# A change to a kernel

A Trainium2 kernel in raw Bass. Each change is traced through the code before it is run; then its result is given, and at the end why.

## The inputs

From the reference program:

~~~python
D_MODEL = 1024
BATCH = 1
SEQ = 512
DEPTH = 2
N_MEM = 256
EPS = 1e-6
HEAD_DIM = 128
RET_HEADS = D_MODEL // (2 * HEAD_DIM)
RET_DK = HEAD_DIM
RET_DV = HEAD_DIM
RET_CHUNK = 128
ROPE_BASE = 10000.0
HG_HEADS = D_MODEL // (2 * HEAD_DIM)
HG_DK = HEAD_DIM
HG_DV = HEAD_DIM
HG_CHUNK = 64
F_FLOOR = 1e-6
DSA_HEADS = D_MODEL // HEAD_DIM
DSA_HD = HEAD_DIM
DSA_BRANCHES = ((128, 1), (512, 4), (2048, 16))
DSA_BLOCK = 128
REL_BUCKETS = 32
REL_MAX_DIST = 2048
XA_HEADS = 4
XA_HD = D_MODEL // XA_HEADS
D_FF = ((8 * D_MODEL // 3 + 127) // 128) * 128
CONV_W = 3
N_EVEN = (DEPTH + 1) // 2
N_ODD = DEPTH // 2
EV_SIZES = (RET_HEADS * RET_DK, RET_HEADS * RET_DK, RET_HEADS * RET_DV, RET_HEADS * RET_DV,
            HG_HEADS * HG_DK, HG_HEADS * HG_DK, HG_HEADS * HG_DV, HG_HEADS * HG_DV)
EV_IN = sum(EV_SIZES)
EV_OUT = RET_HEADS * RET_DV + HG_HEADS * HG_DV
OD_IN = 3 * DSA_HEADS * DSA_HD
OD_OUT = DSA_HEADS * DSA_HD
CTX_LEN = 256
GRID_W = 64
A_GROUPS = 4
def setup_inputs(seed=0):
    out = dict(first_inputs(seed))
    for name, value in second_inputs(seed + 1).items():
        if name != "x":
            out[name + "_2"] = value
    return out
def setup_inputs(seed=0):
    import zlib
    import numpy as np
    out = dict(_drawn_inputs(seed))
    spreads = {}
    factors = {'ev_ret_norm_g': 4.965,
     'ev_hg_norm_g': 4.69,
     'od_q_norm_g': 8.0,
     'od_k_norm_g': 8.0,
     'xa_norm_g': 8.0,
     'xa_mem_norm_g': 8.0,
     'xa_q_norm_g': 8.0,
     'xa_k_norm_g': 8.0,
     'ffn_conv_b': 6.347,
     'norm_mix_w_2': 3.115,
     'norm_ffn_w_2': 3.083,
     'ab_sgu_norm_w_2': 8.0,
     'ab_sgu_b_2': 8.0,
     'ab_rel_bias_2': 8.0,
     'cd_decay_w_fwd_2': 4.219,
     'cd_decay_b_fwd_2': 22.373,
     'cd_decay_w_bwd_2': 3.999,
     'cd_decay_b_bwd_2': 22.876,
     'cd_head_norm_w_2': 8.0}
    for name, (base, spread) in spreads.items():
        noise = np.random.default_rng([zlib.crc32(name.encode()), seed]).standard_normal(out[name].shape)
        drawn = base * np.exp(spread * noise) if base else spread * noise
        out[name] = jnp.asarray(drawn.astype(out[name].dtype))
    for name, factor in factors.items():
        out[name] = (out[name] * factor).astype(out[name].dtype)
    return out
~~~

## The kernel

This version passes the check below. Parts that the changes do not touch are left out, as marked.

~~~python
from contextlib import ExitStack
import numpy as np
import concourse.bass as bass
from concourse import mybir
F32 = mybir.dt.float32
F32R = mybir.dt.float32r
I32 = mybir.dt.int32
ALU = mybir.AluOpType
ACT = mybir.ActivationFunctionType
AX = mybir.AxisListType
P = 128
D = 1024
KD = D // P
SEQ = 512
SIDE = 256
TX = SEQ // P
TS = SIDE // P
TALL = TX + TS
ALL = SEQ + SIDE
# ... lines 20 to 23 left out
RING = 2
SLOT = 2048
BCOLS = SLOT // KD
KQ = 4
BANK = 512
ARENA = 20480
GRID_W = 64
N_BUCKETS = 32
WIN = 14
HEADS8 = 8
CHUNK = 64
# ... lines 35 to 62 left out
    mult = ((delta >= 0) & (delta <= 128)).astype(int) + ((delta >= 0) & (delta % 4 == 0)) + (
        (delta >= 0) & (delta % 16 == 0))
# ... lines 65 to 103 left out
    plan, at = {}, 0
# ... lines 105 to 108 left out
class Kernel:
    def __init__(self, nc, ctx, ins, out):
        self.nc, self.ins, self.out = nc, ins, out
        sb = lambda n, s, dt=F32: ctx.enter_context(nc.sbuf_tensor(n, s, dt))
        self.X = sb("X", [P, TALL, D])
# ... lines 114 to 130 left out
        self.ident, self.flip, self.flip64 = (self.perms[:, i * P:(i + 1) * P] for i in range(3))
        self.ones = sb("ones_sb", [P, P])
        self.stat = sb("stat", [P, 64])
# ... lines 134 to 138 left out
        self.ps = ctx.enter_context(nc.psum_tensor("ps", [P, 8, BANK], F32))
        self.landed = [ctx.enter_context(nc.semaphore(f"weights_landed_{i}")) for i in range(RING + 2)]
        self.chunks, self.issued = [], 0
        self.slot_of, self.before_in_slot, self.last_in_slot, self.turn = [], [], {}, 0
# ... lines 143 to 147 left out
        self.block = ctx.enter_context(nc.Block())
# ... lines 149 to 161 left out
    def add_chunk(self, kt, cols, srcs, place=None):
# ... lines 163 to 174 left out
        kt, cols, _ = self.chunks[i]
        return slots[:, i % n, 0:kt * cols].rearrange("p (k n) -> p k n", k=kt)
    def raw_chunk(self, i):
        kt, cols, _ = self.chunks[i]
        s = self.slot_of[i]
        at = ARENA - (s - RING + 1) * SLOT
# ... lines 181 to 198 left out
        kt = self.chunks[c][0]
# ... lines 200 to 226 left out
    def join(self, eng, *engines, entry=None):
        entry = self.entry if entry is None else entry
        for e in engines:
            for mark in entry.get(e, ()):
                eng.wait_ge(*mark)
        for mark, seen in self.loads:
            if eng not in seen:
                eng.wait_ge(*mark)
                seen.append(eng)
# ... lines 236 to 255 left out
    def up(self, by):
        self.total += by
        if self.engine != "dma":
            self.k.latest[self.lane][self.engine] = (self.handle, self.total)
        return self.handle, by
# ... lines 261 to 270 left out
        engine, what = name.split(":")
# ... lines 272 to 289 left out
    def up(self, by):
        return self.shared.up(by)
# ... lines 292 to 294 left out
        self.at = {e: 0.0 for e in self.bodies}
# ... lines 296 to 319 left out
        def _(pe):
            self.to("pe", x)
        @k.block.scalar
        def _(act):
            self.to("act", x)
        @k.block.vector
        def _(dve):
            self.to("dve", x)
# ... lines 328 to 338 left out
    I, first = k.ins, {}
    def begin(name):
        first[name] = len(k.chunks)
# ... lines 342 to 346 left out
    def by_quarters(w, kt, ks=None):
# ... lines 348 to 351 left out
    def by_rows(w, kt, a=0, b=D, ring4=False):
# ... lines 353 to 361 left out
    def mix(w, names):
        for name, c0, c1, rows in names:
            begin(name)
            by_rows(w, KD, c0, c1) if rows else by_columns(w, c0, c1)
# ... lines 366 to 400 left out
def pipeline(k, name, n, mm, evac, end, banks=tuple(range(8)), owner=None):
    owner = owner or (lambda g: "dve" if g % 2 == 0 else "act")
    nb = len(banks)
    before = lambda g, who: sum(owner(x) == who for x in range(g))
    s_mm_done, s_dve_freed, s_act_freed, s_dve_chain, s_act_chain = stage_sems(k, name, "pe:mm_done", "dve:dve_freed", "act:act_freed", "dve:dve_chain", "act:act_chain")
    block = k.block
    bank = lambda g: k.ps[:, banks[g % nb], :]
    @block.sync
    def _(sp):
        k.stream(sp, end)
    @block.tensor
    def _(pe):
        k.share("pe", 0.5 / n)
        k.join(pe, "pe", "dve", "act", "pool")
        for g in range(n):
            k.share("pe", g / n)
            if g >= nb:
                who = owner(g - nb)
                pe.wait_ge(*(s_dve_freed if who == "dve" else s_act_freed)(before(g - nb + 1, who)))
            mm(pe, g, bank(g)).then_inc(*s_mm_done.up(1))
    @block.vector
    def _(dve):
        link = Chain(dve, s_dve_chain)
        for g in range(n):
            if owner(g) == "dve":
                k.share("dve", g / n)
                dve.wait_ge(*s_mm_done(g + 1))
                evac("dve", dve, g, bank(g), link).then_inc(*s_dve_freed.up(1))
    @block.scalar
    def _(act):
        link = Chain(act, s_act_chain)
        for g in range(n):
            k.share("act", g / n)
            if owner(g) == "act":
                act.wait_ge(*s_mm_done(g + 1))
                evac("act", act, g, bank(g), link).then_inc(*s_act_freed.up(1))
# ... lines 437 to 444 left out
    block = k.block
    @block.sync
    def _(sp):
        k.stream(sp, end)
# ... lines 449 to 515 left out
def take(who, eng, dst, src, scale=1.0):
# ... lines 517 to 522 left out
    for dst, src in loads:
# ... lines 524 to 528 left out
def project_feature(k, name, first, cols, dst, tokens, act_fn=None, scale=None, loads=(), flow=True, lane=None,
# ... lines 530 to 536 left out
    before = lambda g, who: sum(owner(x) == who for x in range(g))
    nb = len(banks)
# ... lines 539 to 542 left out
    block = k.block
# ... lines 544 to 547 left out
    def _(sp):
        if loads:
            s_loaded, = stage_sems(k, name, "dma:loaded")
            begin_loads(k, sp, loads, s_loaded)
        k.stream(sp, first + n)
# ... lines 553 to 576 left out
    def take_out(who, eng, i, freed):
        for g in of[i]:
            if owner(g) == who:
                _, j, (a, b) = groups[g]
                src, m = k.ps[0:width, banks[g % nb], 0:b - a], 2 * i + j
                eng.wait_ge(*s_mm_done(g + 1))
                if act_fn:
                    eng.activation(dst(m, a, b), src, act_fn).then_inc(*freed.up(1))
                else:
                    take(who, eng, dst(m, a, b), src, scale(m) if scale else 1.0).then_inc(*freed.up(1))
# ... lines 587 to 608 left out
    def _(pe):
        for _ in pe_body(pe):
            pass
    @k.block.scalar
    def _(act):
        for _ in act_body(act):
            pass
    @k.block.vector
    def _(dve):
        for _ in dve_body(dve):
            pass
    done()
def project_rows(k, name, first, ncols, kt, tiles, evac, evac_on="both", y=None, loads=(), square=False, flow=True,
# ... lines 622 to 629 left out
    before = lambda g, who: sum(owner(x) == who for x in range(g))
    size = lambda q: min(KQ, kt - q * KQ)
    new_y = lambda i: y is not None and (i < nk or not once)
    nb = len(banks)
# ... lines 634 to 641 left out
    block = k.block
# ... lines 643 to 645 left out
    bank = lambda g: k.ps[:, banks[g % nb], :]
# ... lines 647 to 650 left out
    def _(sp):
        if loads:
            begin_loads(k, sp, loads, s_loaded)
        k.stream(sp, first + n)
# ... lines 655 to 679 left out
    def take_out(who, eng, i, link=None):
        if i % nk != nk - 1:
            return
        c = i // nk
        for x, t in enumerate(tiles):
            g = c * nt + x
            if owner(g) == who:
                eng.wait_ge(*s_used(i + 1))
                evac(who, eng, c, t, bank(g), link).then_inc(*(s_dve_freed if who == "dve" else s_act_freed).up(1))
    def high_parts(act):
# ... lines 690 to 702 left out
        if square:
            for x, t in enumerate(tiles):
# ... lines 705 to 707 left out
                act.activation(k.scratch_sb[:, 0:D], k.X[:, t, :], ACT.Square,
                               accum_out=k.stat[:, t:t + 1]).then_inc(*s_sq.up(1))
# ... lines 710 to 730 left out
def project_token(k, name, first, ncols, dst, tiles, act_fn=None, loads=(), **where):
# ... lines 732 to 738 left out
    def _(act):
        k.join(act, "pe", "dve", "act", "pool")
        act.copy(hi, src).then_inc(*s_y_hi.up(1))
    @k.block.vector
    def _(dve):
        dve.wait_ge(*s_y_hi(1))
        dve.tensor_tensor(lo, src, hi.bitcast(F32), ALU.subtract).then_inc(*s_y_lo.up(1))
    return part, s_y_lo(1)
def add_rows(k, gate):
    def evac(who, dve, c, t, bank, link):
        xs = k.X[:, t, c * BANK:(c + 1) * BANK]
        if gate:
            g, bufs = gate(t, c)
# ... lines 752 to 756 left out
def out_project_all(k, name, first, y, kt, tiles, gate=None, loads=()):
    project_rows(k, name, first, 2, kt, tiles, add_rows(k, gate), "dve", y=y, loads=loads, square=True, flow=False)
    k.squared = set(tiles)
def out_project(k, name, first, y, kt, gate=None, loads=(), early=()):
# ... lines 761 to 763 left out
    s_used, s_added, s_y_hi, s_y_lo, s_chain, s_sq = stage_sems(
# ... lines 765 to 767 left out
    block = k.block
# ... lines 769 to 772 left out
    bank = lambda c, t: k.ps[:, c * TX + t, :]
# ... lines 774 to 780 left out
    def _(sp):
        if loads:
            begin_loads(k, sp, loads, s_loaded)
        k.stream(sp, first + n)
# ... lines 785 to 847 left out
def head_norm(k, name, heads, w, dim, gain, scale_log=None, center=False, gate=None, sq=None, rr=None, ready=None,
# ... lines 849 to 852 left out
    block = k.block
    per = len(heads[0])
    bank = lambda h: k.ps[:, h % 4, 0:w]
# ... lines 856 to 945 left out
def attention(k, name, units, nk, scores, table, v_of, width, out_of, bufs, end=0):
    L, Pb, PT = bufs
    sm = lambda what, u: k.stat[:, 16 + 8 * what + u % 8:17 + 8 * what + u % 8]
    nb = lambda it: -(-nk(it) // P)
# ... lines 950 to 952 left out
    for u, (h, it) in enumerate(units):
        tot += -(-nb(it) // 4)
        ev[u] = tot
    s_scores, s_logits, s_negmax, s_exp, s_recip, s_transposed, s_pt, s_pv, s_out = stage_sems(k, name, "pe:scores", "dve:logits", "dve:negmax", "act:exp", "dve:recip", "pe:transposed", "act:pt", "pe:pv", "dve:out")
    block = k.block
    sbank = lambda u, c: k.ps[:, 2 * (u % 2) + c, :]
    @block.sync
    def _(sp):
        k.stream(sp, end)
    @block.tensor
    def _(pe):
        k.join(pe, "pe", "dve", "act", "pool")
        def do_scores(u):
            h, it = units[u]
            if u >= 2:
                pe.wait_ge(*s_logits(u - 1))
            scores(pe, h, it, [sbank(u, 0), sbank(u, 1)]).then_inc(*s_scores.up(1))
        def do_transposes(u):
            h, it = units[u]
            pe.wait_ge(*s_exp(u + 1))
            if u >= 1:
                pe.wait_ge(*s_pt(ev[u - 1]))
# ... lines 975 to 978 left out
        def do_pv(u):
            h, it = units[u]
            pe.wait_ge(*s_pt(ev[u]))
            if u >= 2:
                pe.wait_ge(*s_out(u - 1))
            for kt in range(nb(it)):
                ins = pe.matmul(k.ps[:, 6 + u % 2, 0:width], PT[:, u % 2, kt, :], v_of(h, kt),
                                start=kt == 0, stop=kt == nb(it) - 1)
            ins.then_inc(*s_pv.up(1))
# ... lines 988 to 995 left out
    def _(dve):
        def softmax_front(u):
            h, it = units[u]
            dve.wait_ge(*s_scores(u + 1))
            if u >= 2:
                dve.wait_ge(*s_exp(u - 1))
            w = nk(it)
            for a in range(0, w, BANK):
                b = min(w, a + BANK)
                src = sbank(u, a // BANK)[:, 0:b - a]
                tb = table(h, it, a, b) if table else None
                dst = L[:, u % 2, a:b]
                if tb is None:
                    ins = dve.tensor_copy(dst, src)
                elif len(tb.shape) == 3:
                    ins = dve.tensor_tensor(dst.rearrange("p (a b) -> p a b", b=tb.shape[2]),
                                            src.rearrange("p (a b) -> p a b", b=tb.shape[2]), tb, ALU.add)
                else:
                    ins = dve.tensor_tensor(dst, src, tb, ALU.add)
            ins.then_inc(*s_logits.up(1))
            dve.wait_ge(*s_logits(u + 1))
            dve.tensor_reduce(sm(0, u), L[:, u % 2, 0:w], AX.X, ALU.max,
                              negate=True).then_inc(*s_negmax.up(1))
        def take_out(u):
            h, it = units[u]
            r = sm(2, u)
            dve.wait_ge(*s_pv(u + 1))
            dve.reciprocal(r, sm(1, u)).then_inc(*s_recip.up(1))
            dve.wait_ge(*s_recip(u + 1))
            dve.tensor_scalar(out_of(h, it), k.ps[:, 6 + u % 2, 0:width], r, None, ALU.mult).then_inc(*s_out.up(1))
        for u in range(n + 4):
            if u < n:
                softmax_front(u)
            if u >= 4:
                take_out(u - 4)
    @block.scalar
    def _(act):
        def copy_pt(u):
            h, it = units[u]
            act.wait_ge(*s_transposed(u + 1))
            if u >= 2:
                act.wait_ge(*s_pv(u - 1))
            for c in range(0, nb(it), 4):
                m = min(4, nb(it) - c)
                act.copy(PT[:, u % 2, c:c + m, :],
                         k.ps[:, 4 + c // 4, 0:m * P].rearrange("p (a b) -> p a b", a=m)).then_inc(*s_pt.up(1))
        for u in range(n + 2):
            if u < n:
                h, it = units[u]
                act.wait_ge(*s_negmax(u + 1))
                if u >= 3:
                    act.wait_ge(*s_transposed(u - 2))
                if u >= 8:
                    act.wait_ge(*s_recip(u - 7))
                w = nk(it)
                act.activation(Pb[:, u % 3, 0:w], L[:, u % 2, 0:w], ACT.Exp, bias=sm(0, u),
# ... lines 1052 to 1057 stand in the diff
            ins = pe.transpose(bank[:, t * P:(t + 1) * P], O[:, t, m * P:(m + 1) * P], k.ident)
        return ins
    pipeline(k, name, nf, mm, lambda who, e, m, bank, link: take(who, e, dst(m), bank[:, 0:tiles * P]), end)
class Arena:
    def __init__(self, k, base=None):
        self.t = k.arena[:] if base is None else base
        self.at = 0
        self.size = self.t.shape[1]
    def __call__(self, *dims):
        n = int(np.prod(dims))
        v = self.t[:, self.at:self.at + n]
        self.at += n
        assert self.at <= self.size, (self.at, self.size)
# ... lines 1071 to 1075 left out
def setup(k):
    I = k.ins
    s_loaded, s_filled = stage_sems(k, "setup", "dma:loaded", "dve:filled")
    block = k.block
    @block.sync
    def _(sp):
        sp.dma_start(k.X[:, 0:TX, :], I["x"][0].rearrange("(t p) d -> p t d", p=P)).then_inc(*s_loaded.up(16))
        sp.dma_start(k.cols[:], I["cols"]).then_inc(*s_loaded.up(16))
        sp.dma_start(k.perms[:], I["ident"]).then_inc(*s_loaded.up(16))
        sp.dma_start(k.picks[0:N_BUCKETS, 0:HEADS8], I["rel_bias"]).then_inc(*s_loaded.up(16))
        sp.dma_start(k.picks[0:N_BUCKETS, HEADS8:], I["bucket"]).then_inc(*s_loaded.up(16))
        k.loading(s_loaded(80))
        k.stream(sp, 0)
    @block.vector
    def _(dve):
        dve.memset(k.ones[:], 1.0)
        dve.memset(k.stat[:], 0.0)
        dve.memset(k.eps[:, 0:1], EPS)
        dve.memset(k.eps[:, 1:2], float(np.log(SIDE ** -0.5)))
        dve.memset(k.eps[:, 2:3], float(np.log(P ** -0.5))).then_inc(*s_filled.up(1))
        dve.wait_ge(*s_filled(1))
def bias_rows(k, row):
    s_picked, s_copied, s_stored = stage_sems(k, "od_rows", "pe:picked", "dve:copied", "dma:stored")
    rb, oh = k.picks[0:N_BUCKETS, 0:HEADS8], k.picks[0:N_BUCKETS, HEADS8:]
    block = k.block
    @block.tensor
    def _(pe):
        k.join(pe, "pe", "dve", "act", "pool")
        pe.matmul(k.ps[0:8, 0, :], rb, oh[:, 0:512], start=True, stop=True)
        pe.matmul(k.ps[0:8, 1, 0:128], rb, oh[:, 512:640], start=True, stop=True).then_inc(*s_picked.up(1))
    @block.vector
    def _(dve):
        k.join(dve, "pe", "dve", "act", "pool")
        dve.wait_ge(*s_picked(1))
        dve.tensor_copy(row[:, 0:512], k.ps[0:8, 0, :])
        dve.tensor_copy(row[:, 512:640], k.ps[0:8, 1, 0:128]).then_inc(*s_copied.up(1))
    @block.sync
    def _(sp):
        sp.wait_ge(*s_copied(1))
        sp.dma_start(k.scratch, row).then_inc(*s_stored.up(16))
        k.loading(s_stored(16))
def rotary(k, name, tiles, table, bufs, banks=tuple(range(8))):
    cos, sin, rot = table[:, 0:SEQ], table[:, SEQ:2 * SEQ], table[:, 2 * SEQ:2 * SEQ + P]
    def mm(pe, g, bank):
        return pe.matmul(bank, rot, tiles[g], start=True, stop=True)
    def evac(who, dve, g, bank, link):
        x, b = tiles[g], bufs[:, g % 2, :]
# ... lines 1123 to 1126 left out
def retention_core(k, q, kk, v, decay, scs, y):
    n = 4
    s_scored, s_pv, s_decayed, s_out = stage_sems(k, "ret", "pe:scores", "pe:pv", "dve:logits", "act:out")
    block = k.block
    at = lambda j: sum(SEQ - i * P for i in range(j))
    sc = lambda h, j: scs[h % 2][:, at(j):at(j) + SEQ - j * P]
    @block.tensor
    def _(pe):
        k.share("pe", 0.02)
        k.join(pe, "pe", "dve", "act", "pool")
        def score(h):
            for j in range(TX):
                k.share("pe", (h + j / TX) / 5)
                if h:
                    pe.wait_ge(*s_decayed(4 * (h - 1) + j + 1))
                pe.matmul(k.ps[:, j, 0:SEQ - j * P], kk[:, h, j * P:(j + 1) * P], q[:, h, j * P:SEQ], start=True,
                          stop=True).then_inc(*s_scored.up(1))
        def mix(h):
            if h >= 2:
                pe.wait_ge(*s_out(h - 1))
            for j in range(TX):
                pe.wait_ge(*s_decayed(4 * h + j + 1))
                ins = pe.matmul(k.ps[:, 4 + h % 2, j * P:SEQ], v[:, j, h * P:(h + 1) * P], sc(h, j), start=j == 0,
                                stop=j == TX - 1)
            ins.then_inc(*s_pv.up(1))
# ... lines 1152 to 1159 left out
    def _(dve):
        k.join(dve, "pe", "dve", "act", "pool")
        for h in range(n):
            for j in range(TX):
                k.share("dve", (h + j / TX) / 5)
                dve.wait_ge(*s_scored(4 * h + j + 1))
                if h >= 2 and j == 0:
                    dve.wait_ge(*s_pv(h - 1))
# ... lines 1168 to 1171 left out
    def _(act):
        k.join(act, "pe", "dve", "act", "pool")
        for h in range(n):
            k.share("act", (h + 1) / 5)
            act.wait_ge(*s_pv(h + 1))
            act.copy(y[:, h], k.ps[:, 4 + h % 2, :]).then_inc(*s_out.up(1))
        k.share("act", 1)
def ap(base, offset, dims):
    return bass.AP(base.tensor, base.offset + offset, [list(base.ap[0])] + dims)
def hgrn_core(k, q, key, lf, v, y, consts, bufs):
# ... lines 1182 to 1187 left out
    s_exp, s_turned_out, s_out, s_scored, s_turned, s_kv, s_mixed, s_cleared = stage_sems(
        k, "hg", "act:hg_exp", "act:hg_turned_out", "act:hg_out", "pe:hg_scored", "pe:hg_turned", "pe:hg_kv",
        "pe:hg_mixed", "pool:hg_cleared")
    block = k.block
# ... lines 1192 to 1195 left out
    def _(pool):
        k.join(pool, "pe", "dve", "act", "pool")
        pool.memset(sc[0], 0.0)
        pool.memset(sc[1], 0.0).then_inc(*s_cleared.up(1))
    @block.tensor
    def _(pe):
        k.share("pe", 0.1)
        k.join(pe, "pe", "dve", "act", "pool")
        def score(h):
# ... lines 1205 to 1232 left out
        def mix(h):
# ... lines 1234 to 1370 left out
def hgrn_gates(k, f, key):
# ... lines 1372 to 1374 left out
    s_exp, s_sig, s_ln, s_mx, s_f, s_chain = stage_sems(k, "hg_f", "act:exp", "act:sig", "act:ln", "dve:mx", "dve:f",
                                                        "dve:chain")
    block = k.block
# ... lines 1378 to 1380 left out
    def _(act):
        k.join(act, "pe", "dve", "act", "pool")
        for h in range(n):
            act.activation(f[:, h], f[:, h], ACT.Sigmoid).then_inc(*s_sig.up(1))
        act.wait_ge(*s_mx(1))
        act.activation(k.stat[:, 40:52], k.stat[:, 40:52], ACT.Exp).then_inc(*s_exp.up(1))
        for h in range(n):
            act.wait_ge(*s_f(h + 1))
            act.activation(f[:, h], f[:, h], ACT.Ln).then_inc(*s_ln.up(1))
# ... lines 1390 to 1414 left out
    def _(act):
        k.join(act, "pe", "dve", "act", "pool")
        for dst, src in loads:
            act.dma_start(dst, src).then_inc(*s_loaded.up(16))
    k.loading(s_loaded(16 * len(loads)))
def even_mixer(k, W):
# ... lines 1421 to 1423 left out
    A, S = Arena(k), Arena(k, spare)
    side = k.X[:, TX:TALL, :].rearrange("p t d -> p (t d)")
# ... lines 1426 to 1428 left out
    at = A.at
# ... lines 1430 to 1433 left out
    A.at = at
# ... lines 1435 to 1447 left out
    rg_ready = project_feature(k, "ret_g", W["ret_g"], 512, lambda m, a, b: rg[:, m, a:b], (0, SEQ), lane=lane,
                               banks=two)
# ... lines 1450 to 1475 left out
def memory_attention(k, W, l):
    norm_transpose(k, f"xa_norm{l}", list(range(TALL)),
                   lambda p, kk: k.col(f"xa_g{l}" if p == "x" else f"mem_g{l}", kk), None, W[f"xa_q{l}"])
    A = Arena(k)
    q, mk, mv = A(KD, SEQ), A(KD, SIDE), A(TS, D)
    L, Pb, PT, sq = A(2, SIDE), A(3, SIDE), A(2, TS, P), A(4, SEQ)
    rr, rr2 = A(4, SEQ), A(4, SIDE)
    H = Arena(k, k.scratch_sb[:])
    O = H(TX, D)
# ... lines 1485 to 1502 left out
    units = [(h, it) for h in range(4) for it in range(TX)]
    def scores(pe, h, it, banks):
        for i in range(2):
            ins = pe.matmul(banks[0][:, 0:SIDE], q[:, 2 * h + i, it * P:(it + 1) * P], mk[:, 2 * h + i, :],
                            start=i == 0, stop=i == 1)
        return ins
# ... lines 1509 to 1513 left out
def conv_ffn(k, W, l):
    norm_transpose(k, f"ffn_norm{l}", list(range(TX)), lambda p, kk: k.col(f"ffn_g{l}", kk), None,
                   W[f"ffn_in{l}"])
    A = Arena(k)
# ... lines 1518 to 1520 left out
    first = W[f"ffn_in{l}"]
    s_zeroed, s_gate, s_up, s_copied, s_chain, s_conv, s_gelu, s_product = stage_sems(k, f"conv{l}", "dve:zeroed", "pe:gate", "pe:up", "act:copied", "dve:chain", "dve:conv", "act:gelu", "dve:product")
    block = k.block
# ... lines 1524 to 1526 left out
    def _(sp):
        k.stream(sp, first + KF)
# ... lines 1529 to 1584 left out
def odd_mixer(k, W):
    spare = k.only_x()
    norm_transpose(k, "od_norm", list(range(TX)), lambda p, kk: k.col("mix_g1", kk), None, W["od_qk"])
    A = Arena(k)
    q, kk_, v = A(KD, SEQ), A(KD, SEQ), A(TX, D)
    U, mult, L, rr2 = A(HEADS8, SEQ), A(SEQ), A(2, SEQ), A(4, SEQ)
    H = Arena(k, k.scratch_sb[:])
# ... lines 1592 to 1598 left out
    k_ready = project_feature(k, "odk", W["od_qk"] + 4, D, lambda m, a, b: kk_[:, m, a:b], (0, SEQ), lane=lane,
                              banks=(4, 5, 6, 7))
    project_token(k, "odv", W["od_v"], 2, lambda i, t: v[:, t, i * BANK:(i + 1) * BANK], list(range(TX)), lane=lane,
                  banks=(4, 5, 6, 7))
# ... lines 1603 to 1617 left out
    PT, O, Pb = H(2, TX, P), H(TX, D), H(3, SEQ)
    units = [(h, it) for h in range(8) for it in range(TX)]
# ... lines 1620 to 1627 left out
def modulation(k, W, l):
    A = Arena(k)
    rows, bias = A(6 * D), A(6 * D)
    sc = A(KD, 2)
    first = W[f"ada{l}"]
    n, nk = 6 * D // BANK, KD // KQ
    pair = [x[:, :, 0:2] for x in (k.hi, k.lo)]
    s_c_hi, s_c_lo, s_silu, s_bias, s_side, s_mm_done, s_freed, s_turned, s_modT, s_stored = stage_sems(k, f"ada{l}", "act:c_hi", "dve:c_lo", "act:silu", "dma:bias", "dma:side", "pe:mm_done", "dve:freed", "pe:turned", "dve:modT", "dma:stored")
    block = k.block
# ... lines 1637 to 1639 left out
    def _(sp):
        k.join(sp, "pe", "dve", "act", "pool")
        b = k.ins["ada_b_2"]
        sp.dma_start(bias[0:2, :], bass.AP(b.tensor, b.offset + l * 6 * D, [[0, 2], [1, 6 * D]])).then_inc(*s_bias.up(16))
        if l == 0:
            sp.dma_start(k.X[:, TX:TALL, :], k.ins["ctx_2"][0].rearrange("(t p) d -> p t d", p=P)).then_inc(*s_side.up(16))
# ... lines 1646 to 1653 left out
    def _(act):
        k.join(act, "pe", "dve", "act", "pool")
        for i, name in enumerate(("c", "cc")):
            act.activation(sc[:, :, i], k.col(name, 0, 8), ACT.Silu).then_inc(*s_silu.up(1))
        act.wait_ge(*s_silu(2))
        act.copy(pair[0], sc).then_inc(*s_c_hi.up(1))
        for i in range(n * nk + 1):
            k.hi_until(act, first + i + 1)
    @block.tensor
    def _(pe):
# ... lines 1664 to 1679 left out
        ins.then_inc(*s_turned.up(1))
    @block.vector
    def _(dve):
# ... lines 1683 to 1686 left out
        for g in range(n):
            k.lo_until(dve, first + min(nk * g + 4, nk * n + 1))
            dve.wait_ge(*s_mm_done(nk * (g + 1)))
            dve.tensor_tensor(rows[0:2, g * BANK:(g + 1) * BANK], k.ps[0:2, g % 4, :],
                              bias[0:2, g * BANK:(g + 1) * BANK], ALU.add).then_inc(*s_freed.up(1))
        dve.wait_ge(*s_turned(1))
        dve.tensor_copy(k.modT[:].rearrange("p a b -> p (a b)"), k.ps[:, 4, 0:96]).then_inc(*s_modT.up(1))
        dve.wait_ge(*s_modT(1))
        for base, name in ((8, f"nm{l}"), (32, f"nf{l}")):
            for i in range(2):
                m = k.modT[:, base:base + 8, i]
                dve.scalar_tensor_tensor(m, m, 1.0, k.col(name, 0, 8), ALU.add, ALU.mult).then_inc(*s_modT.up(1))
        dve.wait_ge(*s_modT(5))
def mod_norm(k, name, tiles, which, end):
    o = 24 * which
    at = lambda base: lambda part, kk: k.modT[:, base + kk, 0 if part == "x" else 1:1 if part == "x" else 2]
    norm_transpose(k, name, tiles, at(o + 8), at(o), end)
# ... lines 1704 to 1710 left out
def sgu(k, A_tables, uT, va, rows):
    wT, bb, tmp, junk = A_tables
    ss, rstd = k.stat[:, 0:6], k.stat[:, 8:14]
    s_sq, s_rstd, s_scaled = stage_sems(k, "sgu_norm", "act:sq", "act:rstd", "dve:scaled")
    block = k.block
    @block.sync
    def _(sp):
        k.join(sp, "pe", "dve", "act", "pool")
        for dst, src in rows:
            sp.dma_start(dst, src).then_inc(k.bias_landed, 16)
    @block.scalar
    def _(act):
        k.join(act, "pe", "dve", "act", "pool")
        for t in range(TALL):
            act.activation(junk, va[:, t, :], ACT.Square, accum_out=ss[:, t:t + 1]).then_inc(*s_sq.up(1))
            act.wait_ge(*s_sq(t + 1))
        act.activation(rstd, ss, ACT.Ln, scale=1.0 / 512, bias=k.eps[:, 0:1]).then_inc(*s_rstd.up(1))
        act.wait_ge(*s_rstd(1))
        act.activation(rstd, rstd, ACT.Exp, scale=-0.5).then_inc(*s_rstd.up(1))
    @block.vector
    def _(dve):
        k.join(dve, "pe", "dve", "act", "pool")
        dve.wait_ge(*s_rstd(2))
        for t in range(TALL):
            dve.tensor_scalar(va[:, t, :], va[:, t, :], rstd[:, t:t + 1], None, ALU.mult).then_inc(*s_scaled.up(1))
        dve.wait_ge(*s_scaled(TALL))
    parts = [(g, a, b) for g in range(4) for a, b in ((0, TX), (TX, TALL))]
# ... lines 1738 to 1743 left out
    def evac(who, dve, i, bank, link):
        g, a, b = parts[i]
        w = b - a
        buf = tmp[:, i % 2, 0:w * P]
        link(dve.scalar_tensor_tensor(buf.rearrange("p (a b) -> p a b", a=w),
                                      bank[:, 0:w * P].rearrange("p (a b) -> p a b", a=w),
                                      k.col("sgun", g), ap(bb[:, g, :], 0, [[0, w], [1, P]]), ALU.mult, ALU.add))
        u = uT[:, g, a * P:b * P]
        return dve.tensor_tensor(u, u, buf, ALU.mult)
    pipeline(k, "sgu", len(parts), mm, evac, 0, owner=lambda g: "dve")
def na_rows(k, hankel):
    nb = k.ins["nbias"]
# ... lines 1756 to 1764 stand in the diff
        k.join(sp, "pe", "dve", "act", "pool")
        sp.dma_start(cmask, k.ins["colmask"]).then_inc(*s_mask.up(16))
    @block.tensor
    def _(pe):
        k.join(pe, "pe", "dve", "act", "pool")
        pe.wait_ge(k.bias_landed, 16 * 2 * HEADS8)
        for h in range(HEADS8):
            for c in range(2):
                g = 2 * h + c
                if g >= 8:
                    pe.wait_ge(*s_added(g - 7))
                pe.matmul(k.ps[:, g % 8, 0:w // 2], k.flip64, hankel[:, h, c * w // 2:(c + 1) * w // 2],
                          start=True, stop=True).then_inc(*s_flipped.up(1))
# ... lines 1778 to 1787 stand in the diff
            n = WIN // 2
            dve.tensor_tensor(table[:, g // 2, (g % 2) * n:(g % 2 + 1) * n, :],
                              k.ps[:, g % 8, 0:w // 2].rearrange("p (j c) -> p j c", j=n),
                              ap(cmask, 0, [[0, n], [1, GRID_W]]), ALU.add).then_inc(*s_added.up(1))
def ab_mixer(k, W):
    modulation(k, W, 0)
    mod_norm(k, "ab_norm", list(range(TALL)), 0, W["ab_u"])
    A = Arena(k)
    y, kk_, v = A(KD, ALL), A(4, ALL), A(TALL, 512)
    at = A.at
    va = A(TALL, 512)
    wT, bb, tmp, junk = A(4, P), A(4, P), A(2, SEQ), A(SEQ)
    uT, q = y[:, 0:4], y[:, 4:8]
    sb = k.ins["ab_sgu_b_2"]
    project_feature(k, "abu", W["ab_u"], 512, lambda m, a, b: uT[:, m, a:b], (0, ALL), act_fn=ACT.Gelu_apprx_tanh,
                    loads=[(wT.rearrange("p a b -> p (a b)"), k.ins["sguT"]),
                           (bb.rearrange("p a b -> p (a b)"), bass.AP(sb.tensor, sb.offset, [[0, P], [1, 4 * P]]))])
    project_token(k, "abva", W["ab_va"], 1, lambda i, t: va[:, t, :], list(range(TALL)), act_fn=ACT.Gelu_apprx_tanh)
    project_feature(k, "abq", W["ab_qk"], 1024, lambda m, a, b: (q if m < 4 else kk_)[:, m % 4, a:b], (0, ALL),
# ... lines 1807 to 1836 stand in the diff
def fourier(k, y, tab, gg, ft):
    time = [tab[:, i * TX * SEQ:(i + 1) * TX * SEQ].rearrange("p (t n) -> p t n", t=TX) for i in range(2)]
    chan = [tab[:, 2 * TX * SEQ + i * P:2 * TX * SEQ + (i + 1) * P] for i in range(2)]
    def over_time(pe, i, bank):
        g, part = i // 2, i % 2
        for t in range(TX):
            ins = pe.matmul(bank, ft[:, t, g * P:(g + 1) * P], time[part][:, t, :], start=t == 0, stop=t == TX - 1)
        return ins
    def over_channels(pe, g, bank):
        pe.matmul(bank, chan[0], gg[:, 2 * g], start=True, stop=False)
        return pe.matmul(bank, chan[1], gg[:, 2 * g + 1], start=False, stop=True)
    pipeline(k, "dft_t", 8, over_time, lambda who, e, i, bank, link: take(who, e, gg[:, i], bank), 0)
    pipeline(k, "dft_c", 4, over_channels, lambda who, e, g, bank, link: take(who, e, y[:, g], bank), 0)
def gla_decay(k, al, a_low, decw, tmp):
    groups = [(m, a, b) for m in range(4) for a, b in ((0, SEQ), (SEQ, ALL))]
    pipeline(k, "gla_z", 8,
# ... lines 1853 to 1855 left out
             lambda who, e, i, bank, link: e.tensor_scalar(
                 al[:, groups[i][0], groups[i][1]:groups[i][2]], bank[:, 0:groups[i][2] - groups[i][1]],
                 k.col("decb", groups[i][0]), None, ALU.add), 0, owner=lambda g: "dve")
    s_neg, s_log, s_sum = stage_sems(k, "gla_ls", "dve:neg", "act:log", "dve:sum")
    block = k.block
    @block.vector
    def _(dve):
        k.join(dve, "pe", "dve", "act", "pool")
        for m in range(4):
            dve.scalar_tensor_tensor(tmp[:, m], al[:, m], -1.0, al[:, m], ALU.mult, ALU.min).then_inc(*s_neg.up(1))
        dve.wait_ge(*s_neg(4))
        for m in range(4):
            dve.wait_ge(*s_log(2 * m + 2))
            dve.scalar_tensor_tensor(al[:, m], al[:, m], 0.0, tmp[:, m], ALU.min, ALU.subtract).then_inc(*s_sum.up(1))
    @block.scalar
    def _(act):
        k.join(act, "pe", "dve", "act", "pool")
        for m in range(4):
            act.wait_ge(*s_neg(m + 1))
            act.activation(tmp[:, m], tmp[:, m], ACT.Exp).then_inc(*s_log.up(1))
            act.wait_ge(*s_log(2 * m + 1))
            act.activation(tmp[:, m], tmp[:, m], ACT.Ln, bias=k.ones[:, 0:1]).then_inc(*s_log.up(1))
def gla_core(k, q, key, al, v, y, consts, bufs):
    now, start, later = consts
    cum, grown, kd, kdT, qe, ke, states, sc, first = bufs
    nc = ALL // CHUNK
    s_sums, s_queries, s_keys, s_pushed, s_state, s_masked, s_chain = stage_sems(
        k, "gla", "dve:gla_sums", "dve:gla_queries", "dve:gla_keys", "dve:gla_pushed", "dve:gla_state", "dve:gla_masked",
        "dve:gla_chain")
    s_exp, s_turned_out, s_out, s_turned, s_kv, s_scored, s_mixed = stage_sems(
        k, "gla", "act:gla_exp", "act:gla_turned_out", "act:gla_out", "pe:gla_turned", "pe:gla_kv", "pe:gla_scored",
        "pe:gla_mixed")
    block = k.block
    order = [[8, 9, 10, 11, 0, 1, 2, 3, 4, 5, 6], [11, 10, 9, 8, 7, 6, 5, 4, 3, 2, 1]]
    kv_at = lambda c: k.ps[:, 2 + 2 * (c % 2) + c // 8, (c % 8) // 2 * P:((c % 8) // 2 + 1) * P]
    rows = lambda h: slice(64 * h, 64 * h + 64)
    marks = lambda h: (6, 7) if h == 0 else (2, 4)
    @block.tensor
    def _(pe):
        k.join(pe, "pe", "dve", "act", "pool")
        for pair in range(2):
            for back in range(2):
# ... lines 1898 to 1901 left out
                elif pair:
                    pe.wait_ge(*s_out(2))
                for t in range(TALL):
                    ins = pe.transpose(k.ps[:, t // 4, (t % 4) * P:(t % 4 + 1) * P], kd[:, back, t * P:(t + 1) * P],
                                       k.ident)
                    if t % 4 == 3 or t == TALL - 1:
                        ins.then_inc(*s_turned.up(1))
# ... lines 1909 to 1920 left out
            for h in range(2):
                n = 2 * pair + h
                if h == 0:
                    pe.wait_ge(*s_queries(2 * pair + 2))
                    pe.wait_ge(*s_keys(2 * pair + 2))
# ... lines 1926 to 1979 left out
    def _(dve):
        k.join(dve, "pe", "dve", "act", "pool")
        link = Chain(dve, s_chain)
        def sums(pair, back):
# ... lines 1984 to 1987 left out
            if back:
                src, dst = ap(al[:, i], ALL - 1, [[-1, ALL]]), ap(cum[:, back], ALL - 1, [[-1, ALL]])
            else:
                src, dst = al[:, i], cum[:, back]
            dve.tensor_tensor_scan(dst, start, src, 0.0, ALU.mult, ALU.add).then_inc(*s_sums.up(1))
        def weigh(pair, back):
# ... lines 1994 to 2002 left out
            end = 0 if back else CHUNK - 1
# ... lines 2004 to 2006 left out
        def run(pair, back):
            x = 2 * pair + back
            end = 0 if back else CHUNK - 1
# ... lines 2010 to 2013 left out
            for n, c in enumerate(todo):
# ... lines 2015 to 2017 left out
                else:
                    at = c * CHUNK + end
# ... lines 2020 to 2025 left out
        def mask(pair, h):
# ... lines 2027 to 2049 left out
def cd_mixer(k, W):
    modulation(k, W, 1)
    mod_norm(k, "cd_norm", list(range(TALL)), 0, W["cd_f"])
    A = Arena(k)
    y = A(KD, SEQ)
    at = A.at
# ... lines 2056 to 2058 left out
    A.at = at
    qk, v, g, al = A(4, ALL), A(TALL, 512), A(4, SEQ), A(4, ALL)
    now, start, later = A(P), A(ALL), A(P).bitcast(I32)
    at = A.at
# ... lines 2063 to 2071 left out
    H = Arena(k, k.scratch_sb[:])
# ... lines 2073 to 2075 left out
    H.at = 0
# ... lines 2077 to 2079 left out
    A.at = at
    states = A(2, 8, P)
    first = A(2, P)
# ... lines 2083 to 2085 left out
    A.at = at
    gate, loads = gate_tables(k, A, 0)
    out_project(k, "cdo", W["mix_out1"], lambda kk, n: y[:, kk:kk + n, :], KD, gate, loads)
def swiglu(k, W, l):
    tiles = list(range(TALL if l == 0 else TX))
    side = l == 0
    mod_norm(k, f"glu_norm{l}", tiles, 1, W[f"glu_in{l}"])
    A = Arena(k)
    act_t = A(KF, ALL if side else SEQ)
    sil = A(2, ALL)
    first = W[f"glu_in{l}"]
    s_mm_done, s_silu, s_product = stage_sems(k, f"glu{l}", "pe:mm_done", "act:silu", "dve:product")
    block = k.block
# ... lines 2099 to 2101 left out
    def _(sp):
        k.stream(sp, first + KF)
# ... lines 2104 to 2155 left out
def final_norm(k):
    A = Arena(k)
# ... lines 2158 to 2160 left out
    block = k.block
    fw = k.ins["final_norm_w_2"]
    @block.sync
    def _(sp):
        k.join(sp, "pe", "dve", "act", "pool")
        sp.dma_start(w, bass.AP(fw.tensor, fw.offset, [[0, P], [1, D]])).then_inc(*s_loaded.up(16))
        for t in range(TX):
            sp.wait_ge(*s_done(t + 1))
            sp.dma_start(k.out[0, t * P:(t + 1) * P, :], o[:, t, :]).then_inc(k.out_stored, 16)
        sp.wait_ge(k.out_stored, 16 * TX)
    @block.scalar
    def _(act):
        k.join(act, "pe", "dve", "act", "pool")
        act.activation(rstd, ss, ACT.Ln, scale=1.0 / D, bias=k.eps[:, 0:1]).then_inc(*s_rstd.up(1))
        act.wait_ge(*s_rstd(1))
        act.activation(rstd, rstd, ACT.Exp, scale=-0.5).then_inc(*s_rstd.up(1))
    @block.vector
    def _(dve):
        k.join(dve, "pe", "dve", "act", "pool")
        dve.wait_ge(*s_loaded(16))
        dve.wait_ge(*s_rstd(2))
        for t in range(TX):
            dve.scalar_tensor_tensor(o[:, t], k.X[:, t, :], rstd[:, t:t + 1], w, ALU.mult, ALU.mult).then_inc(*s_done.up(1))
# ... lines 2184 to 2186 left out
        W = weight_plan(k)
# ... lines 2188 to 2199 left out
def pack_columns(inputs):
    col = lambda a: np.ascontiguousarray(a, dtype=a.dtype).reshape(-1, P).T
    src = {"ret_g": inputs["ev_ret_norm_g"], "hg_g": inputs["ev_hg_norm_g"], "lb": inputs["hg_lb_logits"],
# ... lines 2203 to 2213 left out
def arrays_of(inputs):
# ... lines 2215 to 2224 left out
    nb = np.zeros((HEADS8, 15, P), rb.dtype)
# ... lines 2226 to 2237 left out
    ins = {n[3:]: nc.dram_tensor(n, a.shape, mybir.dt.from_np(a.dtype), kind="ExternalInput").ap()
           for n, a in arrays.items()}
# ... lines 2240 to 2243 left out
~~~

## The check

Each version is built for the chip and then run in the instruction-level simulator with its race detector on. The run must end, and the outputs must be finite and agree with the reference within bounds. A version can fail by a data race, a semaphore race, a deadlock, NaN or inf, wrong values, a read of memory that it has not written, or a refusal by the build. The simulator fills memory that was never written with NaN and refuses most reads of bytes that still belong to an earlier tile.

## Change 1, to the kernel above

~~~diff
--- before.py
+++ after.py
@@ -1052,6 +1052,149 @@
                                accum_out=sm(1, u)).then_inc(*s_exp.up(1))
             if u >= 2:
                 copy_pt(u - 2)
+def attention_pairs(k, name, units, wide, scores, table, v_of, out_of, bufs, end=0):
+    L, Pb, PT, diag, recips = bufs
+    sm = lambda what, u: k.stat[:, 16 + 16 * what + 2 * (u % 8):18 + 16 * what + 2 * (u % 8)]
+    n = len(units)
+    off, w = (SEQ, ALL) if wide else (0, SIDE)
+    nb = w // P
+    turns = 2 * nb // 4
+    per = max(it for _, it in units) + 1
+    s_scores, s_side, s_logits, s_negmax, s_exp, s_recip, s_diag, s_turned, s_pt, s_ptd, s_pv, s_recips, s_out = stage_sems(
+        k, name, "pe:scores", "act:side", "dve:logits", "dve:negmax", "act:exp", "dve:recip", "dve:diag", "pe:transposed",
+        "act:pt", "dve:pt_dve", "pe:pv", "act:recips", "dve:out")
+    block = k.block
+    both = lambda x, m: x.rearrange("p (h n) -> p h n", h=2)[:, :, 0:m]
+    xbanks = lambda u: k.ps[:, 2:4, 0:SIDE] if wide else k.ps[:, 2 * (u % 2):2 * (u % 2) + 2, 0:SIDE]
+    tbank = lambda u, g: k.ps[:, 4 + (turns * u + g) % 2, :]
+    copied = lambda u, g: s_ptd(u + 1) if g == 2 else s_pt(2 * u + g + 1 if wide else u + 1)
+    at = lambda p, it: (0 if wide else SIDE * (p % 2)) + it * P
+    tile = lambda u, x: tbank(u, x // 4)[:, x % 4 * P:(x % 4 + 1) * P]
+    @block.sync
+    def _(sp):
+        k.stream(sp, end)
+    @block.tensor
+    def _(pe):
+        k.join(pe, "pe", "dve", "act", "pool")
+        def score(u):
+            if wide:
+                if u:
+                    pe.wait_ge(*s_logits(u))
+                for j in range(2):
+                    ins = scores(pe, *units[u], j, k.ps[:, j, :], 0, SEQ)
+                if u:
+                    pe.wait_ge(*s_side(u))
+            elif u >= 2:
+                pe.wait_ge(*s_exp(2 * (u - 1)))
+            for j in range(2):
+                ins = scores(pe, *units[u], j, xbanks(u)[:, j], SEQ, ALL)
+            ins.then_inc(*s_scores.up(1))
+        def turn_tiles(u):
+            for g in range(turns):
+                pe.wait_ge(*s_exp(2 * u + 1 + (g > 0 or not wide)))
+                if turns * u + g >= 2:
+                    pe.wait_ge(*copied(*divmod(turns * u + g - 2, turns)))
+                for x in range(4 * g, 4 * g + 4):
+                    ins = pe.transpose(tile(u, x), Pb[:, u % 3, x * P:(x + 1) * P], k.ident)
+                ins.then_inc(*s_turned.up(1))
+        def mix(u):
+            p, it = units[u]
+            pe.wait_ge(*s_pt((turns - 1 if wide else 1) * (u + 1)))
+            if wide:
+                pe.wait_ge(*s_ptd(u + 1))
+            pe.wait_ge(*s_diag(u + 1))
+            if it == 0 and p >= (1 if wide else 2):
+                pe.wait_ge(*s_out(p if wide else p - 1))
+            a = at(p, it)
+            for kt in range(nb):
+                for j in range(2):
+                    pe.matmul(k.ps[64 * j:64 * j + 64, 6, a:a + P], v_of(2 * p + j, kt), PT[:, u % 2, j * nb + kt, :],
+                              start=kt == 0, stop=kt == nb - 1)
+            for j in range(2):
+                ins = pe.matmul(k.ps[64 * j:64 * j + 64, 7, a:a + P], k.ones[:, 0:64], diag[:, u % 2, j, :], start=True,
+                                stop=True)
+            ins.then_inc(*s_pv.up(1))
+        for u in range(n + 3):
+            if u < n:
+                score(u)
+            if 2 <= u <= n + 1:
+                turn_tiles(u - 2)
+            if u >= 3:
+                mix(u - 3)
+    @block.vector
+    def _(dve):
+        def largest(u):
+            p, it = units[u]
+            dve.wait_ge(*s_scores(u + 1))
+            if wide:
+                if u >= 2:
+                    dve.wait_ge(*s_exp(2 * (u - 1)))
+                dve.tensor_tensor(both(L[:, u % 2], SEQ), k.ps[:, 0:2, :], table(p, it), ALU.add).then_inc(*s_logits.up(1))
+                dve.wait_ge(*s_logits(u + 1))
+                dve.wait_ge(*s_side(u + 1))
+                src = both(L[:, u % 2], w)
+            else:
+                src = xbanks(u)
+            dve.tensor_reduce(sm(0, u), src, AX.X, ALU.max, negate=True).then_inc(*s_negmax.up(1))
+        def weights(u):
+            dve.wait_ge(*s_exp(2 * u + 2))
+            dve.reciprocal(sm(2, u), sm(1, u)).then_inc(*s_recip.up(1))
+            dve.wait_ge(*s_recip(u + 1))
+            if u >= 2:
+                dve.wait_ge(*s_pv(u - 1))
+            dve.tensor_tensor(diag[:, u % 2], ap(k.ident, 0, [[0, 2], [1, P]]), ap(sm(2, u), 0, [[1, 2], [0, P]]),
+                              ALU.mult).then_inc(*s_diag.up(1))
+        def copy_pt(u):
+            dve.wait_ge(*s_turned(turns * (u + 1)))
+            if u >= 2:
+                dve.wait_ge(*s_pv(u - 1))
+            dve.tensor_copy(PT[:, u % 2, 8:12].rearrange("p a b -> p (a b)"), tbank(u, 2)).then_inc(*s_ptd.up(1))
+        def take_out(p):
+            dve.wait_ge(*s_recips(p + 1))
+            a = at(p, 0)
+            dve.tensor_tensor(out_of(p), k.ps[:, 6, a:a + per * P], recips[:, p % 2, 0:per * P],
+                              ALU.mult).then_inc(*s_out.up(1))
+        for u in range(n + 4):
+            if u < n:
+                largest(u)
+            if 1 <= u <= n:
+                weights(u - 1)
+            if wide and 2 <= u <= n + 1:
+                copy_pt(u - 2)
+            if u >= 4 and (u - 3) % per == 0:
+                take_out((u - 3) // per - 1)
+    @block.scalar
+    def _(act):
+        def copy_pt(u):
+            if u >= 2:
+                act.wait_ge(*s_pv(u - 1))
+            for g in range(turns - 1 if wide else 1):
+                act.wait_ge(*s_turned(turns * u + g + 1))
+                act.copy(PT[:, u % 2, 4 * g:4 * g + 4].rearrange("p a b -> p (a b)"), tbank(u, g)).then_inc(*s_pt.up(1))
+        for u in range(n + 4):
+            if u < n:
+                if wide:
+                    act.wait_ge(*s_scores(u + 1))
+                    if u >= 2:
+                        act.wait_ge(*s_negmax(u - 1))
+                    act.copy(both(L[:, u % 2], ALL)[:, :, SEQ:ALL], xbanks(u)).then_inc(*s_side.up(1))
+                act.wait_ge(*s_negmax(u + 1))
+                if u >= 3:
+                    act.wait_ge(*s_turned(turns * (u - 2)))
+                if u >= 8:
+                    act.wait_ge(*s_recip(u - 7))
+                for j in range(2):
+                    src = both(L[:, u % 2], ALL)[:, j] if wide else xbanks(u)[:, j]
+                    act.activation(Pb[:, u % 3, j * w:(j + 1) * w], src, ACT.Exp, bias=sm(0, u)[:, j:j + 1],
+                                   accum_out=sm(1, u)[:, j:j + 1]).then_inc(*s_exp.up(1))
+            if 2 <= u <= n + 1:
+                copy_pt(u - 2)
+            if u >= 4 and (u - 3) % per == 0:
+                p = (u - 3) // per - 1
+                act.wait_ge(*s_pv(per * (p + 1)))
+                if p >= 2:
+                    act.wait_ge(*s_out(p - 1))
+                act.copy(recips[:, p % 2, 0:per * P], k.ps[:, 7, at(p, 0):at(p, 0) + per * P]).then_inc(*s_recips.up(1))
 def turn(k, name, O, nf, tiles, dst, end=0):
     def mm(pe, m, bank):
         for t in range(tiles):
@@ -1756,9 +1899,9 @@
     return [(hankel[64 * b:64 * b + 64, h].rearrange("p (j c) -> p j c", j=WIN),
              bass.AP(nb.tensor, nb.offset + (h * 15 + 1 - b) * P, [[1, 64], [P, WIN], [1, GRID_W]]))
             for h in range(HEADS8) for b in range(2)]
-def na_table(k, table, cmask, hankel, kk_, k_even):
+def na_table(k, table, cmask, hankel):
     w = WIN * GRID_W
-    s_mask, s_flipped, s_added, s_keys = stage_sems(k, "na_table", "dma:mask", "pe:flipped", "dve:added", "dve:keys")
+    s_mask, s_flipped, s_added = stage_sems(k, "na_table", "dma:mask", "pe:flipped", "dve:added")
     block = k.block
     @block.sync
     def _(sp):
@@ -1778,10 +1921,6 @@
     @block.vector
     def _(dve):
         k.join(dve, "pe", "dve", "act", "pool")
-        dve.memset(k_even[64:P], 0.0)
-        dve.tensor_copy(k_even[0:64], kk_[0:64]).then_inc(*s_keys.up(1))
-        dve.wait_ge(*s_keys(1))
-        dve.memset(kk_[0:64], 0.0).then_inc(*s_keys.up(1))
         dve.wait_ge(*s_mask(16))
         for g in range(2 * HEADS8):
             dve.wait_ge(*s_flipped(g + 1))
@@ -1807,30 +1946,24 @@
                     scale=lambda m: 0.125 if m < 4 else 1.0)
     project_token(k, "abv", W["ab_v"], 1, lambda i, t: v[:, t, :], list(range(TALL)))
     H = Arena(k, k.scratch_sb[:])
-    k_even, hankel = H(4, ALL), H(HEADS8, WIN * GRID_W)
+    hankel = H(HEADS8, WIN * GRID_W)
     sgu(k, (wT, bb, tmp, junk), uT, va, na_rows(k, hankel))
     A.at = at
     table, cmask = A(HEADS8, WIN, GRID_W), A(GRID_W)
-    na_table(k, table, cmask, hankel, kk_, k_even)
-    H.at = 4 * ALL
-    PT, L, Pb, O = H(2, TALL, P), H(2, ALL), H(3, ALL), H(TALL, 512)
-    keys = lambda h: k_even if h % 2 == 0 else kk_
-    def scores(pe, h, it, banks):
-        qq = q[:, h // 2, it * P:(it + 1) * P]
-        pe.matmul(banks[0], qq, keys(h)[:, h // 2, 0:SEQ], start=True, stop=True)
-        return pe.matmul(banks[1][:, 0:SIDE], qq, keys(h)[:, h // 2, SEQ:ALL], start=True, stop=True)
-    attention(k, "na", [(h, it) for h in range(8) for it in range(TX)], lambda it: ALL, scores,
-              lambda h, it, a, b: table[:, h, 6 - 2 * it:14 - 2 * it, :] if a == 0 else None,
-              lambda h, kt: v[:, kt, h * 64:(h + 1) * 64], 64,
-              lambda h, it: O[:, it, h * 64:(h + 1) * 64], (L, Pb, PT))
-    def ctx_scores(pe, h, it, banks):
-        return pe.matmul(banks[0][:, 0:SIDE], q[:, h // 2, SEQ + it * P:SEQ + (it + 1) * P],
-                         keys(h)[:, h // 2, SEQ:ALL], start=True, stop=True)
-    attention(k, "cx", [(h, it) for h in range(8) for it in range(TS)], lambda it: SIDE, ctx_scores, None,
-              lambda h, kt: v[:, TX + kt, h * 64:(h + 1) * 64], 64,
-              lambda h, it: O[:, TX + it, h * 64:(h + 1) * 64], (L, Pb, PT), end=W["mix_out0"])
-    turn(k, "na_turn", O, 4, TX, lambda m: q[:, m, 0:SEQ])
-    turn(k, "cx_turn", O[:, TX:TALL], 4, TS, lambda m: q[:, m, SEQ:ALL])
+    na_table(k, table, cmask, hankel)
+    H.at = 0
+    L, Pb, PT, diag, recips = H(2, 2 * ALL), H(3, 2 * ALL), H(2, 2 * TALL, P), H(2, 2, P), H(2, SEQ)
+    def scores(first):
+        def one(pe, p, it, j, bank, a, b):
+            r = slice(64 * j, 64 * j + 64)
+            return pe.matmul(bank, q[r, p, first + it * P:first + (it + 1) * P], kk_[r, p, a:b], start=True, stop=True)
+        return one
+    attention_pairs(k, "na", [(p, it) for p in range(4) for it in range(TX)], True, scores(0),
+                    lambda p, it: table[:, 2 * p:2 * p + 2, 6 - 2 * it:14 - 2 * it, :].rearrange("p h j c -> p h (j c)"),
+                    lambda h, kt: v[:, kt, h * 64:(h + 1) * 64], lambda p: q[:, p, 0:SEQ], (L, Pb, PT, diag, recips))
+    attention_pairs(k, "cx", [(p, it) for p in range(4) for it in range(TS)], False, scores(SEQ), None,
+                    lambda h, kt: v[:, TX + kt, h * 64:(h + 1) * 64], lambda p: q[:, p, SEQ:ALL], (L, Pb, PT, diag, recips),
+                    end=W["mix_out0"])
     A.at = at
     gate, loads = gate_tables(k, A, 0)
     out_project_all(k, "abo", W["mix_out0"], lambda kk, n: y[:, kk:kk + n, :], KD, list(range(TALL)), gate, loads)
~~~

### Trace

1. The diff, hunk by hunk.
   - Hunk 1 adds `attention_pairs`. It uses PSUM banks 0 to 3 (scores), 4 and 5 (transposes), 6 (values) and 7 (reciprocals), stat columns 16 to 63, thirteen semaphores, and the buffers L, Pb, PT, diag and recips.
   - Hunks 2 and 3 drop `k_even`, the zeroing of `kk_[0:64]` and `s_keys` from `na_table`.
   - Hunk 4 moves `hankel` to scratch offset 0, lays out H again, replaces both `attention` calls and removes both `turn` calls.

2. Shapes in the wide case: nb = 6, turns = 3, per = 4, n = 16, w = 768. `L[:, u % 2]` is 1536 wide and splits as 2 x 768. The table slice gives 2 x 8 x 64, so 2 x 512, matching `k.ps[:, 0:2, :]`. In the narrow case nb = 2, turns = 1, per = 2, n = 8. Stat columns run 16-31, 32-47 and 48-63, inside 64. These shapes agree.

3. Operands. Scores contract 64 partitions starting at 0 or 64, and each row tile j writes its own bank (0 or 1, 2 or 3). The Trainium skill's PSUM page warns about different row tiles in one bank; within a unit that is avoided. PV outputs start at partition 0 or 64 with 64 columns, which are different quadrants, so `start=True` of j = 1 does not clear the bits of j = 0. `take_out` has one PSUM input and one SBUF input. No operand is refused on these rules.

4. Do the removed zeros matter? The scores now slice `q[r, ...]` and `kk_[r, ...]` to one head's 64 rows, so the other head contributes nothing. The result `v^T PT` lands as head 2p+j at partitions 64j of `q[:, p]`, the layout the turns produced. `ones^T diag` gives the reciprocal of each query in every row. The values are algebraically right.

5. Scratch: L 3072, Pb 4608, PT 3072, diag 512, recips 1024, total 12288 elements against 11520 before. The width of `scratch_sb` is on a left-out line, so nothing is concluded. Hankel is 7168 and is read only before the PE joins in the attention. DVE and ACT reach L only after `s_scores`, which follows the PE's join, so that overwrite is ordered.

6. Transposes: tile index 3u+g alternates banks 4 and 5. For u = 0, g = 2 the wait is `copied(0, 0)` = s_pt(1). For u = 1, g = 0, 1, 2 the waits are s_pt(2), s_ptd(1) and s_pt(3). Each names the copy that last read the bank. The PT writers, ACT for 0 to 7 and DVE for 8 to 11, both wait for s_pv(u-1), meaning mix(u-2). No race here.

7. Score banks: `score(u)` waits s_logits(u) and s_side(u), the readers of unit u-1. The ACT side copy waits s_negmax(u-1), which is the reduce of unit u-2. ACT's own earlier exp read of that L half precedes the copy through the waits: the copy waits s_scores(u+1), and score(u) waited s_side(u), which ACT raised after that read. These close.

8. First trips for progress. At PE trip 2, turn(0) g = 2 waits s_pt(1), which ACT issues in trip 2 after exp(2). Exp(2) needs negmax(3), which needs scores(3), already issued. At DVE trip 3, weights(2) waits s_pv(1), which is mix(0) at PE trip 3. Mix(0) needs s_pt(2), s_ptd(1) and s_diag(1). All come from earlier trips. The pipeline starts.

9. What happens at the first pair boundary? PE trip 7 runs score(7), turn(5), mix(4). Unit 4 is p = 1, it = 0, so `if it == 0 and p >= (1 if wide else 2)` holds and the PE executes `pe.wait_ge(*s_out(p ...))`, which is s_out(1). Only take_out(0) raises s_out to 1.

10. When does DVE issue take_out(0)? The condition is `u >= 4 and (u - 3) % per == 0`. Trip 3 is excluded by u >= 4; trips 4, 5 and 6 give remainders 1, 2 and 3; trip 7 gives 0. So take_out(0) stands last in trip 7, behind largest(7), weights(6) and copy_pt(5).

11. What does weights(6) wait for? `if u >= 2: dve.wait_ge(*s_pv(u - 1))` gives s_pv(5). Each mix increments s_pv once, on its last matmul, so five increments are mix(0) to mix(4). Before trip 7 the PE has finished only mix(0) to mix(3), which is 4. The fifth is mix(4), which sits behind s_out(1).

12. Can anything break that? largest(7) needs s_scores(8), s_exp(12) and s_side(8), all obtainable, so DVE does arrive at weights(6). s_exp(14) comes from ACT trip 6, also obtainable. DVE then stops at s_pv(5), with s_pv at 4. The PE finishes turn(5) as ACT copies its first groups, then stops at s_out(1), with s_out at 0. ACT can finish its trip 7 work, including recips for pair 0, since that needs s_pv(4). It raises neither missing count. No other instruction increments s_pv or s_out in this stage. The cycle is DVE weights(6) -> mix(4) -> take_out(0) -> behind weights(6).

13. Narrow call, briefly. For p >= 2, mix(4) at PE trip 7 waits s_out(1), issued at DVE trip 5, so no such cycle. But mix(2), pair 1, writes bank 6 columns 256 up without waiting for take_out(0), which reads columns 0 to 255 of the same bank and quadrants; bank 7 has the same pattern against the ACT copy. The Trainium skill's PSUM page counts that as a collision. It belongs to "cx", after "na".

14. Ranking. The cycle in "na" is met on every schedule at unit 4, before the narrow call begins. The bank overlap in "cx" would need the run to get past it. The forecast is a hang, with a small residue for the unseen scratch width.

Verdict before the run: it deadlocks (chance of passing: 2 in 100).

### Result

The version deadlocked.

~~~text
DeadlockException: Deadlock detected!
simulate(): machine quiescent with 41 timeline(s) still parked — deadlock:
  Core 0: DVE waits for PE, PE waits for DVE.
  Core 0: DVE is stuck at I-16571 (TensorTensor, kernel.py:1145): pe_pv (Sem1
~~~

## Trying a fix

Steps 9 to 12 found it: the DVE TensorTensor parked on pe_pv is weights(6), before take_out(0), which mix(4) needs. take_out must precede weights; moving it keeps the bank wait. Step 13's "cx" overlap needs that wait for every later pair.

~~~diff
--- before.py
+++ after.py
@@ -1104,6 +1104,6 @@
                 pe.wait_ge(*s_ptd(u + 1))
             pe.wait_ge(*s_diag(u + 1))
-            if it == 0 and p >= (1 if wide else 2):
-                pe.wait_ge(*s_out(p if wide else p - 1))
+            if it == 0 and p >= 1:
+                pe.wait_ge(*s_out(p))
             a = at(p, it)
             for kt in range(nb):
@@ -1158,10 +1158,10 @@
             if u < n:
                 largest(u)
+            if u >= 4 and (u - 3) % per == 0:
+                take_out((u - 3) // per - 1)
             if 1 <= u <= n:
                 weights(u - 1)
             if wide and 2 <= u <= n + 1:
                 copy_pt(u - 2)
-            if u >= 4 and (u - 3) % per == 0:
-                take_out((u - 3) // per - 1)
     @block.scalar
     def _(act):
~~~

At trip 7, take_out(0) needs s_recips(1): ACT reaches it after largest(7), turn(5)'s first two groups and s_pv(4), none behind weights(6). Then mix(4) raises s_pv to 5. In "cx", take_out(0) at trip 5 needs s_pv(2), so mix(2) may wait for it. The remaining risk is a hidden race. Chance of passing: 84 in 100.

The patched version passed the check.

The pass confirms that the cycle in "na" is gone and that "cx" runs clean too; the patched version was not run on a chip. The patch cures the fault and keeps the change. What it gives up is that, in "cx", a pair's `mix` calls could run beside the previous pair's reads of banks 6 and 7; `at` still alternates column halves there. Neither hunk was run alone, so the "cx" overlap stays unconfirmed by a run.

## Why change 1 failed

The deciding rule comes from the code: each engine executes its waits in program order, so a wait that stands ahead of an increment must not need work that is held behind that increment. The old `attention` had no such cycle: it took out every unit, and values alternated between banks 6 and 7. A chip would hang too, since the same counts are unreachable on any timing; the Trainium skill's debugging-hangs page lists unsatisfiable semaphore waits as a cause of hangs.

The trace in hindsight. Steps 9 to 11 decided the verdict, and step 12 shows that ACT supplies neither count. Step 5 left the width of `scratch_sb` open; the run got past the build, so the layout was not refused.

One side remark, in step 13, is partly false; it did not bear on the verdict. In the failing version's "cx", `mix(2)` and `take_out(0)` cannot overlap on bank 6: `take_out(0)` stands behind `weights(4)`, which waits `s_pv(3)`, the end of `mix(2)`. The bank 6 write with no guard against `take_out(0)` is `mix(3)`. On bank 7, `mix(2)` may overlap the ACT copy, which waits only `s_pv(2)`. This second fault is unconfirmed because "na" stopped first.

Moving `take_out` ahead of `weights` removes the order that kept `mix(2)` clear on bank 6, so the patch's first hunk, the wait in `mix`, is needed for `mix(2)` on bank 6 too once its second hunk has moved `take_out`. In the patched version `if it == 0 and p >= 1:` waits `s_out(p)` in both calls, and `take_out` itself waits `s_recips`, which covers the bank 7 reader.

To carry over. When software-pipelined engine loops gain a once-per-group release, write out the trip in which a group ends, and check that no wait placed ahead of the release on its engine needs work that is itself held behind that release.
